# A change to a kernel

A Trainium2 kernel in raw Bass. Each change is traced through the code before it is run; then its result is given, and at the end why.

## The inputs

From the reference program:

~~~python
D_MODEL = 1024
BATCH = 1
SEQ = 1024
DEPTH = 1
RET_HEADS = 4
RET_DK = 128
RET_DV = 256
RET_CHUNK = 128
NSA_HEADS = 8
NSA_KV_GROUPS = 2
NSA_GROUP_HEADS = NSA_HEADS // NSA_KV_GROUPS
NSA_DK = 64
CMP_BLOCK = 32
CMP_STRIDE = 16
CMP_HIDDEN = 256
SEL_BLOCK = 64
SEL_TOPK = 8
WINDOW = 512
D_FF = 2816
CONV_W = 3
EPS = 1e-6
NEG = -1e30
FORCE = 1e9
IN_SIZES = (RET_HEADS * RET_DK, RET_HEADS * RET_DK, RET_HEADS * RET_DV, RET_HEADS * RET_DV,
            NSA_HEADS * NSA_DK,
            NSA_KV_GROUPS * NSA_DK, NSA_KV_GROUPS * NSA_DK, NSA_KV_GROUPS * NSA_DK,
            NSA_KV_GROUPS * NSA_DK, NSA_KV_GROUPS * NSA_DK, NSA_KV_GROUPS * NSA_DK,
            3 * NSA_HEADS, D_MODEL, D_MODEL)
N_IN = sum(IN_SIZES)
_first_inputs = first_inputs
_narrow_inputs = first_inputs
D_MIX = D_MODEL
D_RWKV = D_MIX // 2
D_S5 = D_MIX - D_RWKV
RWKV_HEAD = 64
N_RWKV_HEADS = D_RWKV // RWKV_HEAD
LORA_W = 64
LORA_A = 64
LORA_G = 128
S5_CH = 16
S5_STATE = 64
def setup_inputs(seed=0):
    out = dict(first_inputs(seed))
    for name, value in second_inputs(seed + 1).items():
        if name != "x":
            out[name + "_2"] = value
    return out
def setup_inputs(seed=0):
    import zlib
    import numpy as np
    out = dict(_drawn_inputs(seed))
    spreads = {}
    factors = {'cmp_b1_v': 3.581,
     'b_ada_2': 8.0,
     'rw_w2_2': 8.0,
     'rw_a0_2': 8.0,
     'rw_a2_2': 4.957,
     'rw_k_k_2': 23.07,
     'rw_k_a_2': 7.902,
     'rw_lnx_w_2': 32.166,
     'rw_lnx_b_2': 200.0,
     's5_a_re_2': 64.0,
     's5_a_im_2': 64.0,
     's5_log_dt_2': 64.0,
     's5_b_re_2': 64.0,
     's5_b_im_2': 64.0,
     's5_c_re_2': 64.0,
     's5_c_im_2': 64.0,
     's5_b_glu_2': 28.746,
     's5_gain_2': 24.631}
    for name, (base, spread) in spreads.items():
        noise = np.random.default_rng([zlib.crc32(name.encode()), seed]).standard_normal(out[name].shape)
        drawn = base * np.exp(spread * noise) if base else spread * noise
        out[name] = __import__('jax').numpy.asarray(drawn.astype(out[name].dtype))
    for name, factor in factors.items():
        out[name] = (out[name] * factor).astype(out[name].dtype)
    return out
~~~

## The kernel

This version passes the check below. Parts that the changes do not touch are left out, as marked.

~~~python
from contextlib import ExitStack, contextmanager
import numpy as np
import concourse.bass as bass
from concourse import mybir
P = 128
F32 = mybir.dt.float32
F32R = mybir.dt.float32r
ACT = mybir.ActivationFunctionType
ALU = mybir.AluOpType
AX = mybir.AxisListType.X
S = 1024
D = 1024
KD = D // P
NT = S // P
HALF = 512
NH = S // HALF
FT = 2816 // P
EPS = 1e-6
RQ, RK, RV, RG, NQ = 0, 4, 8, 16, 24
KCR, VCR, KS, VS, KW, VW, GA, GB, GATE = 28, 29, 30, 31, 32, 33, 34, 42, 50
N_PROJ = 51
GATE_COL = 4352
N_GATE = 24
RET_H, RET_DK, RET_DV = 4, 128, 256
NSA_H, NSA_G, NSA_D = 8, 2, 64
NC_PAD, N_CMP = 64, 63
CMP_LEN, CMP_STRIDE, CMP_HID = 32, 16, 256
N_BLK, SEL_K = 16, 8
# ... lines 29 to 36 left out
STEP = 8
# ... lines 38 to 44 left out
    def at(self, name, kib, shape, dtype=F32):
        return self.nc.alloc_sbuf_tensor_at(name, shape, dtype, offset=ARENA + int(kib * KB))
@contextmanager
def phase(nc, names, banks=()):
    with ExitStack() as ctx:
        sems = {n: nc.alloc_semaphore(name=f"{n}_{nc.next_id()}") for n in names.split()}
# ... lines 51 to 53 left out
        nc.clear_and_free_semaphores(list(sems.values()))
        nc.all_engine_barrier()
class Steps:
    def __init__(self, eng, sem, base=0):
        self.eng, self.sem, self.base, self.n = eng, sem, base, 0
    def do(self, ins):
        self.n += 1
        ins.then_inc(self.sem, 1)
        return ins
    def wait(self):
        self.eng.wait_ge(self.sem, self.base + self.n)
    def link(self, ins):
        self.do(ins)
        self.wait()
def both(names):
    return " ".join(f"{n}{b}" for n in names.split() for b in range(2)) + " "
def repeat(eng, n, body, between=None):
    body(0)
    if between:
        between(eng)
    if n == 2:
        body(1)
    elif n > 2:
        with eng.Fori(1, n) as p:
            body(p)
def pairs(eng, n, body, between=None):
    def both_parities(p):
        for b in range(2):
            body(p, b)
# ... lines 83 to 89 stand in the diff
    names += "acc_read0 acc_read1 vector_step scalar_step stored0 stored1 loaded0 loaded1 epilogue_a0 epilogue_a1 epilogue_b0 epilogue_b1 " + extra
    names += RMS_SEMS if norm else ""
    banks = [(n, [P, NH, HALF], F32) for n in ("acc0", "acc1", "tot")[0:3 if norm else 2]]
    hi, lo = rhs
    last_unit = n_units + (1 if then is not None else 0)
    ready_units = 0 if first is None else 1
    def nth(u):
        return u // 2 + 1 - (ready_units if u % 2 == 0 else 0)
    assert then is None or n_units % 2 == 0
    with phase(nc, names, banks) as (block, s, ps):
        acc = [ps["acc0"], ps["acc1"]]
        if norm:
            norm.programs(block, s, ps["tot"], NORM_AT)
        @block.sync
        def _(sp):
            for u in range(ready_units, last_unit):
# ... lines 106 to 108 left out
                tiles, view = (KD, then) if u == n_units else (k_tiles, weight(u))
                sp.dma_start(raw[b][:, 0:tiles, :], view).then_inc(s[f"weight_loaded{b}"], 16)
        @block.gpsimd
        def _(pool):
            for u in range(ready_units, last_unit):
                b = u % 2
                tiles = KD if u == n_units else k_tiles
                pool.wait_ge(s[f"weight_loaded{b}"], 16 * nth(u))
                if u >= 2:
                    pool.wait_ge(s[f"products_done{b}"], u // 2)
                pool_high(nc, w_hi[b][:, 0:tiles, :], raw[b][:, 0:tiles, :], mem.one).then_inc(s[f"hi_done{b}"], 1)
                pool.wait_ge(s[f"hi_done{b}"], nth(u))
                nc.gpsimd.tensor_tensor(w_lo[b][:, 0:tiles, :], raw[b][:, 0:tiles, :], w_hi[b][:, 0:tiles, :],
# ... lines 122 to 127 stand in the diff
                b = u % 2
                if u >= ready_units:
                    pe.wait_ge(s[f"split_done{b}"], nth(u))
                if u >= 2:
                    pe.wait_ge(s[f"acc_read{b}"], u // 2)
                ready = (lambda k: norm.ready(pe, k)) if norm and u == 0 else None
                three_pass(nc, acc[b], w_hi[b], w_lo[b], hi, lo, k_tiles, ready=ready).then_inc(s[f"products_done{b}"], 1)
        epilogue(block, s, acc, ps)
def pool_high(nc, out, x, one):
    return nc.gpsimd.tensor_tensor(out, x, one.unsqueeze(2).broadcast_to(x.shape), ALU.mult)
def three_pass(nc, acc, w_hi, w_lo, hi, lo, k_tiles, w_cols=slice(0, P), ready=None):
    last = None
    for k in range(k_tiles):
        if ready:
            ready(k)
        last = tile_products(nc, acc, w_hi, w_lo, hi, lo, k, k_tiles, w_cols)
    return last
def tile_products(nc, acc, w_hi, w_lo, hi, lo, k, k_tiles, w_cols=slice(0, P), halves=NH):
    for i, (w, x) in enumerate(((w_hi, hi), (w_hi, lo), (w_lo, hi))):
        for t in range(halves):
            last = nc.tensor.matmul(acc[:, t, :], w[:, k, w_cols], x[:, k, t * HALF:(t + 1) * HALF],
                                    start=(k == 0 and i == 0), stop=(k == k_tiles - 1 and i == 2))
# ... lines 150 to 154 left out
PRM = {}
# ... lines 156 to 161 left out
ADA = 256
# ... lines 163 to 170 left out
class FirstTiles:
    def __init__(self, nc, mem, env, ins, gain):
        self.nc, self.env, self.ins = nc, env, ins
# ... lines 174 to 179 left out
        self.rows = [mem.at(f"prm_rows{r}", 193 + 0.5 * r, [P, P]) for r in range(PRM_ROWS)]
# ... lines 181 to 184 left out
    def load_identity(self, sp, s):
        sp.dma_start(self.env["ident"][:], self.ins["k_ident"]).then_inc(s["const_loaded"], 16)
# ... lines 187 to 191 left out
    def act_part(self, act, s, halves):
        nc, env, stats = self.nc, self.env, self.stats
        def square(i):
            act.wait_ge(s[f"x_in{i}"], 16)
            if i >= 2:
                act.wait_ge(s["inverted"], i - 1)
            nc.scalar.activation(self.square[i % 2][:], self.xin[i][:], ACT.Square, accum_out=stats[:, 0, i:i + 1]).then_inc(s["squared"], 1)
        def root(i):
            act.wait_ge(s["inverted"], i + 1)
# ... lines 201 to 205 left out
        def high(i):
# ... lines 207 to 218 left out
    def dve_part(self, dve, s, normed, rows_ps):
        nc, env, stats = self.nc, self.env, self.stats
        steps = Steps(dve, s["start_step"])
        def inverse(i):
            dve.wait_ge(s["squared"], i + 1)
            steps.link(nc.vector.tensor_scalar(stats[:, 1, i:i + 1], stats[:, 0, i:i + 1], 1.0 / D, EPS, ALU.mult, ALU.add))
            nc.vector.reciprocal(stats[:, 1, i:i + 1], stats[:, 1, i:i + 1]).then_inc(s["inverted"], 1)
        def diagonal(i):
# ... lines 227 to 231 left out
            nc.vector.tensor_scalar(self.diag[i % 2][:], env["ident"][:], stats[:, 2, i:i + 1], None, ALU.mult).then_inc(s["diag_done"], 1)
# ... lines 233 to 243 left out
        def low(i):
            c = slice(i * P, (i + 1) * P)
            dve.wait_ge(s["hi_done"], i + 1)
            nc.vector.tensor_tensor(env["lo"][:, :, c], self.mid[i % 2][:], env["hi"][:, :, c], ALU.subtract).then_inc(s["lo_done"], 1)
# ... lines 248 to 263 left out
    def turn_raw(self, pe, s, halves, i):
        nc, ident = self.nc, self.env["ident"]
# ... lines 266 to 284 left out
    def turn_rows(self, pe, s, rows_ps):
        nc, ident = self.nc, self.env["ident"]
# ... lines 287 to 292 left out
def rms_programs(nc, mem, env, block, s, tot, name, at, tails, act_middle=None, ready_sums=None):
    xT, ones, ident = env["xT"], env["ones"], env["ident"]
# ... lines 295 to 326 left out
        steps = Steps(dve, s["norm_step"])
# ... lines 328 to 347 left out
class SplitNorm:
    pool_unit = 1
    def __init__(self, nc, mem, env, name, gain=None, scale=None, shift=None, sums=None):
        self.nc, self.mem, self.env, self.name, self.gain, self.scale, self.shift = nc, mem, env, name, gain, scale, shift
        self.sums = sums
    def programs(self, block, s, tot, at, act_middle=None):
        nc, prm, xT, gain, scale, shift = self.nc, self.env["prm"], self.env["xT"], self.gain, self.scale, self.shift
        hi = self.env["hi"]
# ... lines 356 to 379 left out
    def first_low(self, dve):
        nc, hi, lo = self.nc, self.env["hi"], self.env["lo"]
# ... lines 382 to 384 left out
    def pool_part(self, pool):
        nc, hi, lo = self.nc, self.env["hi"], self.env["lo"]
# ... lines 387 to 394 left out
class TwoNorms(SplitNorm):
    def programs(self, block, s, tot, other, at):
        nc, prm, xT, hi = self.nc, self.env["prm"], self.env["xT"], self.env["hi"]
        ones, ident = self.env["ones"], self.env["ident"]
# ... lines 399 to 403 left out
        first, second = compact[:, 0:NT], compact[:, NT:2 * NT]
# ... lines 405 to 460 left out
def norm_out(nc, mem, env, name, gain, out, sums):
    xT, prm, ident, ones = env["xT"], env["prm"], env["ident"], env["ones"]
    diag = [mem.at(f"{name}_diag{k}", 104 + 0.5 * k, [P, P]) for k in range(KD)]
    compact = mem.at(f"{name}_compact", 110, [P, NT])
    rows = [mem.at(f"{name}_rows{i}", 128 + 4 * i, [P, D]) for i in range(NT)]
    o = out.rearrange("a (i p) d -> (a i) p d", p=P)
    TURNS = 3
    banks = [("tot", [P, HALF], F32)] + [(f"turn{b}", [P, KD, P], F32) for b in range(TURNS)]
# ... lines 469 to 513 left out
def residual_gemm(nc, mem, env, name, weight, rhs, k_tiles, first, sums, xsave, gate=None, norm=None):
    xT, prm = env["xT"], env["prm"]
    sq = mem.at(f"{name}_sq", 202.5, [P, S])
    def epilogue(block, s, acc, ps):
# ... lines 518 to 550 left out
    gemm(nc, mem, name, KD, k_tiles, weight, rhs, epilogue, extra="square_done sum_done x_kept " + (norm.SEMS if norm else ""), first=first,
         norm=norm)
# ... lines 553 to 560 left out
    first = list(range(FT))
# ... lines 562 to 583 left out
def feed_forward(nc, mem, env, name, up, down, kind, norm, sums, spill, xsave, gate=None, w_ada=None):
    xT, prm, ident, ones = env["xT"], env["prm"], env["ident"], env["ones"]
# ... lines 586 to 1060 left out
            steps = Steps(dve, s["vector_step"])
# ... lines 1062 to 1271 left out
def projections_and_retention(nc, mem, env, w_in, projT, Y, s5d, N_, selT, ocmp, then, ins):
    prm, ident, hi, lo = env["prm"], env["ident"], env["hi"], env["lo"]
    N = len(PROJ_UNITS)
# ... lines 1275 to 1279 left out
    at = 104
# ... lines 1281 to 1288 left out
    on = [mem.at(f"ret_on{q}", 183 + q, [P, RET_DV]) for q in range(2)]
# ... lines 1290 to 1299 left out
    rows = mem.at("s5_rows", 172, [GP, 3, P])
# ... lines 1301 to 1330 left out
    bias = mem.at("cmp_bias", 190, [P, NSA_H, NC_PAD])
# ... lines 1332 to 1334 left out
    before = mem.at("cmp_before", 196, [P, N_BLK, N_BLK])
# ... lines 1336 to 1339 left out
    small = mem.at("cmp_small", 206.3125, [P, 4, NSA_H])
# ... lines 1341 to 1353 left out
    banks = [("acc0", [P, NH, HALF], F32), ("acc1", [P, NH, HALF], F32), ("tot", [P, NH, HALF], F32), ("turn", [P, HALF], F32), ("s5", [P, HALF], F32)]
    with phase(nc, names, banks) as (block, s, ps):
# ... lines 1356 to 1373 left out
        sc = side[:].rearrange("p (h c) -> p h c", c=NC_PAD)
# ... lines 1375 to 1506 left out
            def split(u):
                b = u % 2
                pool.wait_ge(s[f"weight_loaded{b}"], 16 * (u // 2 + 1))
                if u >= 2:
                    pool.wait_ge(s[f"products_done{b}"], u // 2)
                pool_high(nc, w_hi[b][:], raw[b][:], mem.one).then_inc(s[f"weight_high{b}"], 1)
                pool.wait_ge(s[f"weight_high{b}"], u // 2 + 1)
                nc.gpsimd.tensor_tensor(w_lo[b][:], raw[b][:], w_hi[b][:], ALU.subtract).then_inc(s[f"weight_split{b}"], 1)
# ... lines 1515 to 1870 left out
        def _(dve):
            steps = Steps(dve, s["vector_step"])
# ... lines 1873 to 1992 left out
            def s5_input_factors():
                wide = lambda v: v.unsqueeze(2).broadcast_to([P, GP, S5_C])
                t0, t1 = (x[:, :, 0:S5_C] for x in ct)
# ... lines 1996 to 2002 left out
            def s5_inputs(q):
# ... lines 2004 to 2011 left out
                t0, t1 = (x[:, :, 0:STEP, :] for x in tmp)
# ... lines 2013 to 2062 left out
            def s5_turns(known):
# ... lines 2064 to 2066 left out
                t0, t1 = (x[:, :, 0:n] for x in ct)
# ... lines 2068 to 2096 left out
            def copy_gates():
                nc.vector.memset(pg[:], 0.0).then_inc(s["pg_cleared"], 1)
                dve.wait_ge(s["gates_turned"], 1)
                nc.vector.tensor_copy(N_["gates"][:], gate_ps).then_inc(s["gates_copied"], 1)
            wide = [P, NSA_H, NC_PAD]
            def tile_softmax(i):
                dve.wait_ge(s["scores_done"], i + 1)
                dve.wait_ge(s["bias_in"], 16 * (i + 1))
                tt(e[:], sc, bias[:], ALU.add).then_inc(s["scores_taken"], 1)
                dve.wait_ge(s["scores_taken"], i + 1)
                steps.link(nc.vector.tensor_reduce(small[:, 0, :], e[:], AX, ALU.max))
                tt(e[:], e[:], small[:, 0, :].unsqueeze(2).broadcast_to(wide), ALU.subtract).then_inc(s["exp_in"], 1)
                dve.wait_ge(s["exp_done"], i + 1)
# ... lines 2110 to 2140 left out
            def tile_output(i):
                dve.wait_ge(s["o_done"], i + 1)
                if i > 0:
                    dve.wait_ge(s["o_stored"], 16 * i)
                gates = N_["gates"][:, i, 0:NSA_H].unsqueeze(2).broadcast_to([P, NSA_H, NSA_D])
                tt(o_tile[:].rearrange("p (h d) -> p h d", d=NSA_D), side[:].rearrange("p (h d) -> p h d", d=NSA_D),
                   gates, ALU.mult).then_inc(s["o_taken"], 1)
            def copy_values(n):
# ... lines 2149 to 2152 left out
                dst = (N_["vs"], N_["vw"])[j]
                nc.vector.tensor_copy(dst[:, 4 * half:4 * half + 4, :].rearrange("p i c -> p (i c)"), side[:]).then_inc(s["vrow_copied"], 1)
# ... lines 2155 to 2217 left out
class SplitTiles:
    pool_unit = 1
    def __init__(self, nc, x, hi, lo):
        self.nc, self.x, self.hi, self.lo = nc, x, hi, lo
    def programs(self, block, s, tot, at):
        nc, x, hi, lo = self.nc, self.x, self.hi, self.lo
# ... lines 2224 to 2229 left out
        def _(dve):
            for k in range(KD):
                dve.wait_ge(s["hi_done"], k + 1)
                nc.vector.tensor_tensor(lo[:, k, :], x(k), hi[:, k, :], ALU.subtract).then_inc(s["lo_done"], 1)
# ... lines 2234 to 2237 left out
def load_queries(nc, sp, qh, projT, selT, ins, h, sem):
    sp.dma_start(qh[0:NSA_D], projT[h * NSA_D + NQ * P:(h + 1) * NSA_D + NQ * P, :]).then_inc(sem, 16)
    sp.dma_start(qh[NSA_D:NSA_D + N_BLK], selT[h // 4 * N_BLK:(h // 4 + 1) * N_BLK, :]).then_inc(sem, 16)
    sp.dma_start(qh[NSA_D + N_BLK:NSA_D + N_KROWS], ins["k_alibi"][h]).then_inc(sem, 16)
def split_queries(nc, steps, one, qh, q_high, q_low):
    low, blk = slice(0, NSA_D), slice(NSA_D, NSA_D + N_KROWS)
    for half in (low, slice(NSA_D, P)):
        steps.link(nc.gpsimd.tensor_tensor(q_high[half], qh[low], one[low].broadcast_to([NSA_D, S]), ALU.mult))
# ... lines 2246 to 2252 stand in the diff
        self.N, self.projT, self.selT, self.ins = N, projT, selT, ins
        self.one = mem.one
        self.raw = [mem.at(f"nsa_kraw{j}", 168 + 8 * j, [P, NSA_G, S]) for j in range(2)]
    def programs(self, block, s, tot, at):
        super().programs(block, s, tot, at)
        nc, N, raw, projT, ins = self.nc, self.N, self.raw, self.projT, self.ins
        rows = NSA_D + N_KROWS
        low = slice(0, NSA_D)
        @block.gpsimd
        def _(pool):
            for j, t in enumerate((KS, KW)):
# ... lines 2264 to 2270 stand in the diff
        @block.scalar
        def _(act):
            act.wait_ge(s["lo_done"], KD)
            for j, (both_parts, blk) in enumerate(((N["ks_both"], N["ks_blk"]), (N["kw_both"], N["kw_blk"]))):
                act.wait_ge(s["keys_in"], 64)
                nc.scalar.activation(both_parts[low], raw[j][low], ACT.Copy).then_inc(s["keys_high"], 1)
                nc.scalar.activation(blk[0:rows], raw[j][0:rows], ACT.Copy).then_inc(s["keys_rest"], 1)
        @block.vector
        def _(dve):
            for j, both_parts in enumerate((N["ks_both"], N["kw_both"])):
                dve.wait_ge(s["keys_high"], j + 1)
                nc.vector.tensor_tensor(both_parts[NSA_D:P], raw[j][low], both_parts[low], ALU.subtract).then_inc(s["keys_rest"], 1)
    def pool_part(self, pool):
        N, s = self.N, self.s
# ... lines 2285 to 2291 stand in the diff
        ks_blk=mem.at("nsa_ks_blk", 144, [P, NSA_G, S], F32R),
        kw_both=mem.at("nsa_kw_both", 152, [P, NSA_G, S], F32R),
        kw_blk=mem.at("nsa_kw_blk", 160, [P, NSA_G, S], F32R),
        vs=mem.at("nsa_vs", 36, [P, NT, P]),
        vw=mem.at("nsa_vw", 187, [P, NT, P]),
        gates=mem.at("nsa_gates", 205.5625, [P, NT, N_GATE]),
# ... lines 2298 to 2322 stand in the diff
    NG = len(GROUPS)
    before.append(NG)
    with phase(nc, names, banks) as (block, s, ps):
        def groups_of(j, parity=None):
            return [n for n in range(before[j], before[j + 1]) if parity is None or n % 2 == parity]
# ... lines 2328 to 2434 stand in the diff
                for n in groups_of(j, 0):
                    copy_group(act, n, lambda o, x: nc.scalar.activation(o, x, ACT.Copy))
                if j + 2 < NJ:
                    exps(j + 2)
# ... lines 2439 to 2469 stand in the diff
            for j in range(NJ):
                if j + 1 < NJ:
                    weight(j + 1)
                if j + 2 < NJ:
# ... lines 2474 to 2482 stand in the diff
        mbuf = mem.at(f"{name}_other", 200, [P, S])
    st = [mem.at(f"{name}_stage{b}", (128 if store is not None else 92) + 4 * b, [P, S]) for b in range(2)]
    halves = lambda x: x.rearrange("p (h t) -> p h t", h=NH)
    def epilogue(block, s, acc, ps):
        @block.scalar
        def _(act):
            def body(p, b):
                u = 2 * p + b
                act.wait_ge(s[f"acc_read{b}"], p)
                act.dma_start(gbuf[b][:], gate[bass.ds(u * P, P), :]).then_inc(s[f"loaded{b}"], 16)
                act.wait_ge(s[f"loaded{b}"], 16 * p + 16)
                nc.scalar.activation(gbuf[b][:], gbuf[b][:], ACT.Sigmoid).then_inc(s[f"epilogue_a{b}"], 1)
                if store is not None:
                    act.wait_ge(s[f"acc_read{b}"], p + 1)
                    act.dma_start(store[bass.ds(u * P, P), :], st[b][:]).then_inc(s[f"stored{b}"], 16)
                else:
                    act.wait_ge(s["merged"], u)
                    act.dma_start(mbuf[:], other[bass.ds(u * P, P), :]).then_inc(s[f"stored{b}"], 16)
            pairs(act, KD, body)
            for b in range(2):
                act.wait_ge(s[f"stored{b}"], 16 * (KD // 2))
        @block.vector
        def _(dve):
            def body(p, b):
                u = 2 * p + b
                dve.wait_ge(s[f"products_done{b}"], p + 1)
                if store is not None:
                    dve.wait_ge(s[f"stored{b}"], 16 * p)
                dve.wait_ge(s[f"epilogue_a{b}"], p + 1)
                nc.vector.tensor_tensor(halves(st[b][:]), acc[b][:], halves(gbuf[b][:]), ALU.mult).then_inc(s[f"acc_read{b}"], 1)
                if store is None:
                    m_hi, m_lo = split
                    tile = lambda x: x[:, bass.ds(u, 1), :].rearrange("p k t -> p (k t)")
                    dve.wait_ge(s[f"acc_read{b}"], p + 1)
                    dve.wait_ge(s[f"stored{b}"], 16 * p + 16)
                    nc.vector.tensor_tensor(st[b][:], st[b][:], mbuf[:], ALU.add).then_inc(s["merged"], 1)
                    dve.wait_ge(s["merged"], u + 1)
                    nc.vector.tensor_scalar(tile(m_hi), st[b][:], 1.0, None, ALU.mult).then_inc(s[f"epilogue_b{b}"], 1)
                    dve.wait_ge(s[f"epilogue_b{b}"], p + 1)
                    nc.vector.tensor_tensor(tile(m_lo), st[b][:], tile(m_hi), ALU.subtract).then_inc(s["vector_step"], 1)
                    dve.wait_ge(s["vector_step"], u + 1)
            pairs(dve, KD, body)
    return epilogue
# ... lines 2526 to 2550 left out
    at, count = {}, {b: 0 for b in RWKV_BANKS}
# ... lines 2552 to 2624 left out
def rwkv(nc, mem, env, zT, rw, ins, then, channel):
    prm, ident, hi, lo, xT = env["prm"], env["ident"], env["hi"], env["lo"], env["xT"]
    T, NL = RWKV_TILES, RWKV_LEVELS
    at = rwkv_bank_uses()
    GT, H, ST, eyew = (mem.at(f"rw_{n}", 4 * i, [P, 16, L]) for i, n in enumerate(("GT", "H", "ST", "eyew")))
    rh = mem.at("rw_rh", 16, [P, S])
    Y = [mem.at(f"rw_y{b}", 20 + 4 * b, [P, S]) for b in range(2)]
# ... lines 2632 to 2653 left out
    rows = [slice(0, L), slice(L, P)]
# ... lines 2655 to 2660 left out
    banks = [(n, [P, 2, HALF], F32) for n in "XWPQ"]
    with phase(nc, names, banks) as (block, s, ps):
        X, W, PB, QB = (ps[n] for n in "XWPQ")
# ... lines 2664 to 2691 left out
        def _(pe):
# ... lines 2693 to 2890 left out
            def gates(f):
# ... lines 2892 to 3064 left out
                nc.scalar.activation(tile_of(hi, f), Y[f % 2][:], ACT.Copy).then_inc(s["high"], 1)
# ... lines 3066 to 3132 left out
            steps = Steps(pool, s["pool_step"])
# ... lines 3134 to 3186 left out
            nc.gpsimd.tensor_tensor(w_lo[:], raw[:], w_hi[:], ALU.subtract).then_inc(s["weight_split"], 1)
# ... lines 3188 to 3190 left out
            st = Steps(dve, s["vector_step"])
# ... lines 3192 to 3396 left out
def projections2_and_s5(nc, mem, env, w_in2, proj2T, uperm, yperm, xsave, gated, gate_rs, s5d, sums, rw, ins):
    prm, hi, lo, xT = env["prm"], env["hi"], env["lo"], env["xT"]
    units = list(range(UU, N_PROJ2)) + [ZLO, ZG] + list(range(ZLO))
    opened = {ZLO: rw["lora"], ZG: rw["glo"]}
    N, NU, NG = N_PROJ2 + 4, N_PROJ2 - UU, 4
# ... lines 3402 to 3433 left out
    norm = TwoNorms(nc, mem, env, "norm_mix2", gain=PRM["norm_final"], scale=ADA + 8, shift=ADA, sums=sums)
# ... lines 3435 to 3442 left out
    banks = [("acc0", [P, NH, HALF], F32), ("acc1", [P, NH, HALF], F32), ("tot", [P, NH, HALF], F32), ("zy", [P, NH, HALF], F32)]
    with phase(nc, names, banks) as (block, s, ps):
# ... lines 3445 to 3487 left out
        def _(pool):
            def split(u):
                b = u % 2
                pool.wait_ge(s[f"weight_loaded{b}"], 16 * (u // 2 + 1))
                if u >= 2:
                    pool.wait_ge(s[f"products_done{b}"], u // 2)
                n = tiles_of(u)
                pool_high(nc, w_hi[b][:, 0:n, :], raw[b][:, 0:n, :], mem.one).then_inc(s[f"weight_high{b}"], 1)
                pool.wait_ge(s[f"weight_high{b}"], u // 2 + 1)
                nc.gpsimd.tensor_tensor(w_lo[b][:, 0:n, :], raw[b][:, 0:n, :], w_hi[b][:, 0:n, :], ALU.subtract).then_inc(s[f"weight_split{b}"], 1)
# ... lines 3498 to 3545 left out
                nc.tensor.transpose(tot[0:NT, 1, 0:P], compact[:], env["ident"][:]).then_inc(s["gate_turned"], 1)
# ... lines 3547 to 3549 left out
                    last = nc.tensor.matmul(tot[:, h, c:c + P], env["ident"][0:NT, i:i + 1].broadcast_to([NT, P]), row[:], start=True, stop=True)
# ... lines 3551 to 3580 left out
        def _(act):
            rows = yperm.rearrange("(g o c) j m -> o j c g m", o=2, c=S5_C)
            def store(u):
# ... lines 3584 to 3587 left out
                if u < NU:
                    nc.scalar.activation(permuted(b, 0), in_chunks(b, 0), ACT.Copy).then_inc(s[f"acc_half{b}"], 1)
                    dst = uperm.rearrange("r j m -> r (j m)")[u * P:(u + 1) * P, :]
                else:
                    if u == NU:
                        act.wait_ge(s["rest_done"], 1)
                    dst = opened.get(t, stage[b])[:]
                    nc.scalar.activation(dst.rearrange("p (h t) -> p h t", h=NH), acc[b][:], ACT.Identity,
                                         scale=rest[:, t:t + 1]).then_inc(s[f"acc_half{b}"], 1)
                    dst = proj2T[t * P:(t + 1) * P, :]
# ... lines 3598 to 3613 left out
            def gate(u):
# ... lines 3615 to 3662 left out
        def _(dve):
            steps = Steps(dve, s["vector_step"])
# ... lines 3665 to 3746 left out
            nc.vector.reciprocal(compact[:], compact[:]).then_inc(s["gate_inverse"], 1)
            read(N - 1)
class GatedTiles:
    SEMS = "x_back0 x_back1 gated_scaled "
    pool_unit = 1
    def __init__(self, nc, mem, env, gated, gate_rs, xsave):
        self.nc, self.env, self.gated, self.gate_rs, self.xsave = nc, env, gated, gate_rs, xsave
# ... lines 3754 to 3758 left out
    def programs(self, block, s, tot, at):
        nc, prm, hi, lo, zz, rs, xT = self.nc, self.env["prm"], self.env["hi"], self.env["lo"], self.zz, self.rs, self.env["xT"]
# ... lines 3761 to 3769 left out
        def _(dve):
            for k in range(4):
# ... lines 3772 to 3775 left out
                nc.vector.tensor_tensor(lo[:, 4 + k, :], zz[:, k, :], hi[:, 4 + k, :], ALU.subtract).then_inc(s["lo_done"], 1)
# ... lines 3777 to 3839 left out
def build(nc, ins, out):
    mem = Memory(nc)
    env = dict(
        xT=mem.at("xT", 0, [P, KD, S]),
        prm=mem.at("prm", 32, [P, PRM_COLS]),
        ident=mem.at("ident", 34, [P, P]),
        ones=mem.at("ones", 35, [P, P]),
        hi=mem.at("h_hi", 40, [P, KD, S], F32R),
        lo=mem.at("h_lo", 72, [P, KD, S], F32R),
    )
    mem.one = env["ones"][:, 0:1]
    mem.weights = [[mem.at(f"{n}{b}", at + 4 * b, [P, KD, P], F32 if n == "raw" else F32R) for b in range(2)]
                   for n, at in (("raw", 104), ("whi", 112), ("wlo", 120))]
    h = (env["hi"], env["lo"])
    scratch = lambda name, shape: nc.dram_tensor(name, shape, F32, kind="Internal").ap()
    projT = scratch("projT", [N_PROJ * P, S])
    proj2T = scratch("proj2T", [N_PROJ2 * P, S])
    yaT = scratch("yaT", [D, S])
    ocmp = scratch("ocmp", [P, NT, NSA_H * NSA_D])
    selT = scratch("selT", [NSA_G * N_BLK, S])
# ... lines 3860 to 3866 left out
    s5d = dict(vin=scratch("s5_vin", [P, GP, 2, P]), wc=scratch("s5_wc", [P, 2, GP, STEP + 1, S5_C]),
               tab=scratch("s5_tab", [P, 3, GP, NCK]), kall=scratch("s5_kall", [S5_C, S5_G, STEP, S5_C]))
    w_in = ins["w_in"].rearrange("a (k p) n -> (a p) k n", p=P)
# ... lines 3870 to 3879 stand in the diff
         gated_epilogue(nc, mem, "nsa_out", projT[GB * P:(GB + KD) * P, :], other=yaT, split=merged), extra="merged ", first=0, then=columns(ins["w_out"], KD)(0))
    sums, sums_g = (mem.at(f"square_sums{i}", (36, 202.5)[i], [P, S]) for i in range(2))
    residual_gemm(nc, mem, env, "mix_out", columns(ins["w_out"], KD), merged, KD, 0, sums, xmid)
    up = ins["w_up"].rearrange("a (k p) n -> (a p) k n", p=P)
    rows = lambda w: (lambda f: w.rearrange("a (f p) n -> f (a p) n", p=P)[f])
# ... lines 3885 to 3892 left out
    residual_gemm(nc, mem, env, "mix2_out", columns(ins["w_out_2"], KD), h, KD, 0, sums, xmid, gate=ADA + 16, norm=channel)
    up2 = [ins[n].rearrange("a (k p) n -> (a p) k n", p=P) for n in ("ffn_w_gate_2", "ffn_w_up_2")]
    feed_forward(nc, mem, env, "ffn2", lambda i, f: up2[i][:, :, f * P:f * P + P], rows(ins["ffn_w_down_2"]), "silu",
                 (None, ADA + 32, ADA + 24), [(None, sums)], spill, xmid, gate=ADA + 40)
# ... lines 3897 to 3909 left out
~~~

## The check

Each version is built for the chip and then run in the instruction-level simulator with its race detector on. The run must end, and the outputs must be finite and agree with the reference within bounds. A version can fail by a data race, a semaphore race, a deadlock, NaN or inf, wrong values, a read of memory that it has not written, or a refusal by the build. The simulator fills memory that was never written with NaN and refuses most reads of bytes that still belong to an earlier tile. The race detector takes semaphore waits and drains, with what follows from them, as order. Queue order serves between TensorE's matmuls and transposes, except in the row-tile case below; on another engine it does not order a compute instruction's write after an earlier compute instruction's read, whatever the distance. It also counts as data races, when nothing orders them, two engines on one PSUM bank and 32-partition quadrant, reads included; two matmuls from different row tiles of one tiling mode into one bank and quadrant; and two Pool instructions in which different Q7 cores both read or both write the same 16 partitions, the cores being counted from each operand's start partition. A wait on an engine's compute instruction covers its earlier compute instructions. Most reads of SBUF or PSUM bytes last written under another tensor's name are refused, padding included.

## Change 1, to the kernel above

~~~diff
--- before.py
+++ after.py
@@ -83,7 +83,7 @@
     repeat(eng, n // 2, both_parities, between)
     if n % 2:
         body(n // 2, 0)
-def gemm(nc, mem, name, n_units, k_tiles, weight, rhs, epilogue, extra="", norm=None, first=None, then=None):
+def gemm(nc, mem, name, n_units, k_tiles, weight, rhs, epilogue, extra="", norm=None, first=None, then=None, after=None):
     order = (1, 0) if first == 1 else (0, 1)
     raw, w_hi, w_lo = ([x[b] for b in order] for x in mem.weights)
     names = "weight_loaded0 weight_loaded1 hi_done0 hi_done1 split_done0 split_done1 products_done0 products_done1 "
@@ -122,6 +122,8 @@
                                         ALU.subtract).then_inc(s[f"split_done{b}"], 1)
                 if norm and u == norm.pool_unit:
                     norm.pool_part(pool)
+            if after:
+                after(pool)
         @block.tensor
         def _(pe):
             for u in range(n_units):
@@ -2246,7 +2248,7 @@
     steps.link(nc.gpsimd.tensor_tensor(q_low[blk], qh[blk], one[blk].broadcast_to([N_KROWS, S]), ALU.mult))
     return nc.gpsimd.tensor_tensor(q_low[low], qh[low], q_high[low], ALU.subtract)
 class SplitTilesAndKeys(SplitTiles):
-    SEMS = "keys_in keys_high keys_rest edges_in query_in query_step query_split "
+    SEMS = "keys_in keys_high keys_rest edges_in query_in query_step query_split second_in second_step second_split "
     pool_unit = 5
     def __init__(self, nc, mem, x, hi, lo, N, projT, selT, ins):
         super().__init__(nc, x, hi, lo)
@@ -2264,7 +2266,7 @@
                 k = projT[t * P:(t + 1) * P, :].rearrange("(g d) t -> d g t", d=NSA_D)
                 pool.dma_start(raw[j][low], k).then_inc(s["keys_in"], 16)
                 pool.dma_start(raw[j][NSA_D:rows], ins[("k_krows", "k_wrows")[j]]).then_inc(s["keys_in"], 16)
-            load_queries(nc, pool, N["qh"][0], projT, self.selT, ins, 0, s["query_in"])
+            load_queries(nc, pool, N["qh"], projT, self.selT, ins, 0, s["query_in"])
             pool.dma_start(N["edges"][:], ins["k_edges"]).then_inc(s["edges_in"], 16)
             pool.dma_start(N["eye"][:], ins["k_ident"]).then_inc(s["edges_in"], 16)
             pool.wait_ge(s["edges_in"], 32)
@@ -2285,7 +2287,15 @@
         pool.wait_ge(s["query_in"], 48)
         pool.wait_ge(s["keys_rest"], 4)
         steps = Steps(pool, s["query_step"])
-        split_queries(self.nc, steps, self.one, N["qh"][0], N["q_high"][0], N["q_low"][0]).then_inc(s["query_split"], 1)
+        split_queries(self.nc, steps, self.one, N["qh"], N["q_high"][0][0], N["q_low"][0][0]).then_inc(s["query_split"], 1)
+        load_queries(self.nc, pool, N["q_raw"][0][1], self.projT, self.selT, self.ins, 1, s["second_in"])
+    def second_queries(self, pool):
+        N, s = self.N, self.s
+        pool.wait_ge(s["query_split"], 1)
+        pool.wait_ge(s["second_in"], 48)
+        steps = Steps(pool, s["second_step"])
+        split_queries(self.nc, steps, self.one, N["q_raw"][0][1], N["q_high"][0][1], N["q_low"][0][1]).then_inc(s["second_split"], 1)
+        pool.wait_ge(s["second_split"], 1)
 def nsa_buffers(mem):
     return dict(
         ks_both=mem.at("nsa_ks_both", 136, [P, NSA_G, S], F32R),
@@ -2298,25 +2308,28 @@
         edges=mem.at("nsa_edges", 184, [P, 2 * P], F32R),
         eye=mem.at("nsa_eye", 185, [P, P], F32R),
         o=mem.at("nsa_o", 56, [P, NT, NSA_H * NSA_D]),
-        qh=[mem.at(f"att_q{b}", (200, 128)[b], [P, S]) for b in range(2)],
-        q_high=[mem.at(f"att_q_high{b}", 168 + 4 * b, [P, S], F32R) for b in range(2)],
-        q_low=[mem.at(f"att_q_low{b}", 176 + 4 * b, [P, S], F32R) for b in range(2)],
+        qh=mem.at("att_q", 200, [P, S]),
+        q_high=[[mem.at(f"att_q_high{e}{b}", at + 4 * b, [P, S], F32R) for b in range(2)] for e, at in enumerate((168, 88))],
+        q_low=[[mem.at(f"att_q_low{e}{b}", at + 4 * b, [P, S], F32R) for b in range(2)] for e, at in enumerate((176, 96))],
+        q_raw=[[mem.at(f"att_q_raw{e}{b}", at + 4 * b, [P, S]) for b in range(2)] for e, at in enumerate((176, 96))],
     )
 def nsa_attend(nc, mem, env, N, projT, selT, ocmp, then, ins):
     ident, hi, lo = env["ident"], env["hi"], env["lo"]
-    qh, q_high, q_low = N["qh"], N["q_high"], N["q_low"]
-    prob = [mem.at(f"att_prob{r}", 108 + 8 * r, [P, S]) for r in range(2)]
-    probT = [mem.at(f"att_probT{r}", 124 + 8 * r, [P, NT, P]) for r in range(2)]
-    small = [mem.at(f"att_small{r}", 204 + 0.5 * r, [P, 4]) for r in range(2)]
+    q_raw, q_high, q_low = N["q_raw"], N["q_high"], N["q_low"]
+    prob = [mem.at(f"att_prob{b}", 108 + 8 * b, [P, S]) for b in range(2)]
+    probT = [mem.at(f"att_probT{i}", at, [P, NT, P]) for i, at in enumerate((124, 132, 192, 196))]
+    small = [mem.at(f"att_small{b}", 204 + 0.5 * b, [P, 4]) for b in range(2)]
     raw, w_hi, w_lo = (x[0][:, 0:4, :] for x in mem.weights)
-    names = both("q_in q_split scores_done max_done exp_done inverted scaled grouped group_copied o_done o_read") + "o_in0 o_in1 o_in2 o_in3 o_in4 o_in5 o_in6 o_in7 vector_step pool_step weight_loaded weight_high weight_split"
-    banks = [(f"sc{r}", [P, S], F32) for r in range(2)] + [(f"{n}{r}", [P, HALF], F32) for n in ("pt", "ob") for r in range(2)]
-    JOBS = [(h, i, r) for h in range(NSA_H) for i in range(NT) for r in range(2)]
-    NJ, PER_HEAD = len(JOBS), 2 * NT
+    NP = NSA_H // 2
+    names = both("scores_done max_done exp_done inverted scaled grouped group_copied o_done o_read q_in q_split")
+    names += "o_in0 o_in1 o_in2 o_in3 o_in4 o_in5 o_in6 o_in7 vector_step pool_step weight_loaded weight_high weight_split"
+    banks = [(f"sc{b}", [P, S], F32) for b in range(2)] + [(f"{n}{b}", [P, HALF], F32) for n in ("pt", "ob") for b in range(2)]
+    JOBS = [(p, b, i, r) for p in range(NP) for i in range(NT) for r in range(2) for b in range(2)]
+    NJ, PER_PAIR = len(JOBS), 4 * NT
     first = lambda i, r: 0 if r == 0 else max(0, i - WINDOW // P)
     tiles = lambda i, r: i + 1 - first(i, r)
     GROUPS, before = [], []
-    for j, (h, i, r) in enumerate(JOBS):
+    for j, (p, b, i, r) in enumerate(JOBS):
         before.append(len(GROUPS))
         for g in range(-(-tiles(i, r) // 4)):
             GROUPS.append((j, 4 * g, min(4, tiles(i, r) - 4 * g)))
@@ -2328,107 +2341,108 @@
         @block.sync
         def _(sp):
             sp.dma_start(raw, then).then_inc(s["weight_loaded"], 16)
-            for h in range(1, NSA_H):
-                p, b = divmod(h, 2)
-                before_it = p - 1 + b
-                if before_it > 0:
-                    sp.wait_ge(s[f"q_split{b}"], before_it)
-                load_queries(nc, sp, qh[b], projT, selT, ins, h, s[f"q_in{b}"])
-                if h == 1:
+            for p in range(1, NP):
+                for b in range(2):
+                    if p > 1:
+                        sp.wait_ge(s[f"q_split{b}"], p - 1)
+                        sp.wait_ge(s[f"scores_done{b}"], PER_PAIR // 2 * (p - 1))
+                    load_queries(nc, sp, q_raw[p % 2][b], projT, selT, ins, 2 * p + b, s[f"q_in{b}"])
+                if p == 1:
                     for i in range(NT):
                         sp.dma_start(N["o"][:, i, :], ocmp[:, i, :]).then_inc(s[f"o_in{i}"], 16)
         @block.gpsimd
         def _(pool):
             steps = Steps(pool, s["pool_step"])
-            def split(h):
-                p, b = divmod(h, 2)
-                pool.wait_ge(s[f"q_in{b}"], 48 * (p + b))
-                if p > 0:
-                    pool.wait_ge(s["scores_done1"], NT * (h - 1))
-                split_queries(nc, steps, mem.one, qh[b], q_high[b], q_low[b]).then_inc(s[f"q_split{b}"], 1)
-            split(1)
+            def split(p, b):
+                pool.wait_ge(s[f"q_in{b}"], 48 * p)
+                if p > 1:
+                    pool.wait_ge(s[f"scores_done{b}"], PER_PAIR // 2 * (p - 1))
+                split_queries(nc, steps, mem.one, q_raw[p % 2][b], q_high[p % 2][b], q_low[p % 2][b]).then_inc(s[f"q_split{b}"], 1)
             pool.wait_ge(s["weight_loaded"], 16)
             pool_high(nc, w_hi, raw, mem.one).then_inc(s["weight_high"], 1)
             pool.wait_ge(s["weight_high"], 1)
             nc.gpsimd.tensor_tensor(w_lo, raw, w_hi, ALU.subtract).then_inc(s["weight_split"], 1)
-            for h in range(2, NSA_H):
-                split(h)
+            for p in range(1, NP):
+                for b in range(2):
+                    split(p, b)
         @block.tensor
         def _(pe):
             def scores(j):
-                h, i, r = JOBS[j]
-                p, b = divmod(h, 2)
-                if i == 0 and h > 0:
-                    pe.wait_ge(s[f"q_split{b}"], p + b)
-                pe.wait_ge(s[f"exp_done{r}"], j // 2)
+                p, b, i, r = JOBS[j]
+                if i == 0 and r == 0 and p > 0:
+                    pe.wait_ge(s[f"q_split{b}"], p)
+                pe.wait_ge(s[f"exp_done{b}"], j // 2)
                 n, f, rows = tiles(i, r) * P, first(i, r) * P, NSA_D + N_KROWS
                 both_parts, high = (N["ks_both"], N["ks_blk"]) if r == 0 else (N["kw_both"], N["kw_blk"])
                 q = slice(i * P, (i + 1) * P)
                 for c in range(0, n, HALF):
                     w = min(HALF, n - c)
-                    out, k = ps[f"sc{r}"][:, c:c + w], slice(f + c, f + c + w)
+                    out, k = ps[f"sc{b}"][:, c:c + w], slice(f + c, f + c + w)
                     edge, diagonal = n > WINDOW and r == 1 and c == 0, c + w == n
-                    nc.tensor.matmul(out, q_low[b][0:rows, q], high[0:rows, p // 2, k], start=True, stop=False, skip_group_check=True)
-                    last = nc.tensor.matmul(out, q_high[b][:, q], both_parts[:, p // 2, k], start=False, stop=not (edge or diagonal), skip_group_check=True)
+                    nc.tensor.matmul(out, q_low[p % 2][b][0:rows, q], high[0:rows, p // 2, k], start=True, stop=False, skip_group_check=True)
+                    last = nc.tensor.matmul(out, q_high[p % 2][b][:, q], both_parts[:, p // 2, k], start=False, stop=not (edge or diagonal), skip_group_check=True)
                     if edge:
                         last = nc.tensor.matmul(out[:, 0:P], N["eye"][:], N["edges"][:, P:2 * P], start=False, stop=True, skip_group_check=True)
                     if diagonal:
                         last = nc.tensor.matmul(out[:, w - P:w], N["eye"][:], N["edges"][:, 0:P], start=False, stop=True, skip_group_check=True)
-                last.then_inc(s[f"scores_done{r}"], 1)
+                last.then_inc(s[f"scores_done{b}"], 1)
             def turns(j):
-                r = JOBS[j][2]
-                pe.wait_ge(s[f"scaled{r}"], j // 2 + 1)
+                b = j % 2
+                pe.wait_ge(s[f"scaled{b}"], j // 2 + 1)
                 for n in groups_of(j):
                     _, t0, nt = GROUPS[n]
                     pe.wait_ge(s[f"group_copied{n % 2}"], n // 2)
                     for t in range(nt):
-                        last = nc.tensor.transpose(ps[f"pt{n % 2}"][:, t * P:(t + 1) * P], prob[r][:, (t0 + t) * P:(t0 + t + 1) * P], ident[:])
+                        last = nc.tensor.transpose(ps[f"pt{n % 2}"][:, t * P:(t + 1) * P], prob[b][:, (t0 + t) * P:(t0 + t + 1) * P], ident[:])
                     last.then_inc(s[f"grouped{n % 2}"], 1)
-            def values(j):
-                h, i, r = JOBS[j]
-                p, b = divmod(h, 2)
-                for n in groups_of(j):
+            def values(m):
+                p, _, i, r = JOBS[2 * m]
+                for n in groups_of(2 * m) + groups_of(2 * m + 1):
                     pe.wait_ge(s[f"group_copied{n % 2}"], n // 2 + 1)
-                out = ps[f"ob{i % 2}"][b * NSA_D:(b + 1) * NSA_D, 0:P]
+                out = [ps[f"ob{i % 2}"][b * NSA_D:(b + 1) * NSA_D, 0:P] for b in range(2)]
                 if r == 0:
-                    if h == 0:
+                    if p == 0:
                         pe.wait_ge(s[f"o_in{i}"], 16)
-                    pe.wait_ge(s[f"o_read{i % 2}"], h * (NT // 2) + i // 2)
-                    nc.tensor.matmul(out, N["o"][:, i, h * NSA_D:(h + 1) * NSA_D], ident[:], start=True, stop=False)
+                    pe.wait_ge(s[f"o_read{i % 2}"], p * (NT // 2) + i // 2)
+                    for b in range(2):
+                        h = 2 * p + b
+                        nc.tensor.matmul(out[b], N["o"][:, i, h * NSA_D:(h + 1) * NSA_D], ident[:], start=True, stop=False)
                 v = N["vs"] if r == 0 else N["vw"]
                 cols = slice(p // 2 * NSA_D, (p // 2 + 1) * NSA_D)
                 for t in range(tiles(i, r)):
-                    last = nc.tensor.matmul(out, v[:, first(i, r) + t, cols], probT[r][:, t, :],
-                                            start=False, stop=(r == 1 and t == tiles(i, r) - 1))
-                last.then_inc(s[f"o_done{r}"], 1)
+                    end = t == tiles(i, r) - 1
+                    for b in range(2):
+                        last = nc.tensor.matmul(out[b], v[:, first(i, r) + t, cols], probT[(2 * m + b) % 4][:, t, :],
+                                                start=False, stop=(r == 1 and end))
+                        if end:
+                            last.then_inc(s[f"o_done{b}"], 1)
             scores(0)
             scores(1)
             for j in range(NJ):
                 if j + 2 < NJ:
                     scores(j + 2)
                 turns(j)
-                if j > 0:
-                    values(j - 1)
-            values(NJ - 1)
+                if j > 1 and j % 2 == 0:
+                    values(j // 2 - 1)
+            values(NJ // 2 - 1)
         def copy_group(eng, n, op):
             j, t0, nt = GROUPS[n]
-            r = JOBS[j][2]
             eng.wait_ge(s[f"grouped{n % 2}"], n // 2 + 1)
-            if j >= 2:
-                eng.wait_ge(s[f"o_done{r}"], j // 2)
-            dst = probT[r][:, t0:t0 + nt, :].rearrange("p t c -> p (t c)")
+            if j >= 4:
+                eng.wait_ge(s[f"o_done{j % 2}"], j // 2 - 1)
+            dst = probT[j % 4][:, t0:t0 + nt, :].rearrange("p t c -> p (t c)")
             op(dst, ps[f"pt{n % 2}"][:, 0:nt * P]).then_inc(s[f"group_copied{n % 2}"], 1)
         @block.scalar
         def _(act):
             def exps(j):
-                h, i, r = JOBS[j]
-                act.wait_ge(s[f"max_done{r}"], j // 2 + 1)
+                p, b, i, r = JOBS[j]
+                act.wait_ge(s[f"max_done{b}"], j // 2 + 1)
                 if j >= 2:
                     n = before[j - 1] - 1
                     act.wait_ge(s[f"grouped{n % 2}"], n // 2 + 1)
                 n = tiles(i, r) * P
-                nc.scalar.activation(prob[r][:, 0:n], ps[f"sc{r}"][:, 0:n], ACT.Exp, bias=small[r][:, 0:1],
-                                     accum_out=small[r][:, 1:2]).then_inc(s[f"exp_done{r}"], 1)
+                nc.scalar.activation(prob[b][:, 0:n], ps[f"sc{b}"][:, 0:n], ACT.Exp, bias=small[b][:, 0:1],
+                                     accum_out=small[b][:, 1:2]).then_inc(s[f"exp_done{b}"], 1)
             exps(0)
             exps(1)
             for j in range(NJ):
@@ -2439,31 +2453,31 @@
         @block.vector
         def _(dve):
             def maxima(j):
-                h, i, r = JOBS[j]
-                dve.wait_ge(s[f"scores_done{r}"], j // 2 + 1)
-                dve.wait_ge(s[f"exp_done{r}"], j // 2)
-                nc.vector.tensor_reduce(small[r][:, 0:1], ps[f"sc{r}"][:, 0:tiles(i, r) * P], AX, ALU.max, negate=True).then_inc(s[f"max_done{r}"], 1)
+                p, b, i, r = JOBS[j]
+                dve.wait_ge(s[f"scores_done{b}"], j // 2 + 1)
+                dve.wait_ge(s[f"exp_done{b}"], j // 2)
+                nc.vector.tensor_reduce(small[b][:, 0:1], ps[f"sc{b}"][:, 0:tiles(i, r) * P], AX, ALU.max, negate=True).then_inc(s[f"max_done{b}"], 1)
             steps = Steps(dve, s["vector_step"])
             def weight(j):
-                h, i, r = JOBS[j]
-                dve.wait_ge(s[f"exp_done{r}"], j // 2 + 1)
-                dve.wait_ge(s[f"scaled{r}"], j // 2)
-                nc.vector.reciprocal(small[r][:, 2:3], small[r][:, 1:2]).then_inc(s[f"inverted{r}"], 1)
-                gate = (1 + r) * NSA_H + h
+                p, b, i, r = JOBS[j]
+                dve.wait_ge(s[f"exp_done{b}"], j // 2 + 1)
+                dve.wait_ge(s[f"scaled{b}"], j // 2)
+                nc.vector.reciprocal(small[b][:, 2:3], small[b][:, 1:2]).then_inc(s[f"inverted{b}"], 1)
+                gate = (1 + r) * NSA_H + 2 * p + b
                 n = tiles(i, r) * P
-                dve.wait_ge(s[f"inverted{r}"], j // 2 + 1)
-                nc.vector.tensor_scalar(prob[r][:, 0:n], prob[r][:, 0:n], small[r][:, 2:3], N["gates"][:, i, gate:gate + 1],
-                                        ALU.mult, ALU.mult).then_inc(s[f"scaled{r}"], 1)
-            def output(j):
-                h, i, r = JOBS[j]
-                p, b = divmod(h, 2)
+                dve.wait_ge(s[f"inverted{b}"], j // 2 + 1)
+                nc.vector.tensor_scalar(prob[b][:, 0:n], prob[b][:, 0:n], small[b][:, 2:3], N["gates"][:, i, gate:gate + 1],
+                                        ALU.mult, ALU.mult).then_inc(s[f"scaled{b}"], 1)
+            def output(m):
+                p, _, i, r = JOBS[2 * m]
                 if r == 0:
                     return
-                dve.wait_ge(s["o_done1"], j // 2 + 1)
-                rows, c = slice(b * NSA_D, (b + 1) * NSA_D), slice(i * P, (i + 1) * P)
-                out = ps[f"ob{i % 2}"][rows, 0:P]
-                steps.link(nc.vector.tensor_copy(hi[rows, p, c], out))
-                nc.vector.tensor_tensor(lo[rows, p, c], out, hi[rows, p, c], ALU.subtract).then_inc(s[f"o_read{i % 2}"], 1)
+                for b in range(2):
+                    dve.wait_ge(s[f"o_done{b}"], m + 1)
+                c = slice(i * P, (i + 1) * P)
+                out = ps[f"ob{i % 2}"][:, 0:P]
+                steps.link(nc.vector.tensor_copy(hi[:, p, c], out))
+                nc.vector.tensor_tensor(lo[:, p, c], out, hi[:, p, c], ALU.subtract).then_inc(s[f"o_read{i % 2}"], 1)
             maxima(0)
             maxima(1)
             weight(0)
@@ -2474,9 +2488,9 @@
                     maxima(j + 2)
                 for n in groups_of(j, 1):
                     copy_group(dve, n, lambda o, x: nc.vector.tensor_copy(o, x))
-                if j > 0:
-                    output(j - 1)
-            output(NJ - 1)
+                if j > 2 and j % 2 == 1:
+                    output((j - 3) // 2)
+            output(NJ // 2 - 1)
 def gated_epilogue(nc, mem, name, gate, store=None, other=None, split=None):
     gbuf = [mem.at(f"{name}_gate{b}", 192 + 4 * b, [P, S]) for b in range(2)]
     if store is None:
@@ -3870,10 +3884,10 @@
     Y = [mem.at(f"ret_Y{h}", 136 + 8 * h, [P, 2, S]) for h in range(RET_H)]
     N = nsa_buffers(mem)
     projections_and_retention(nc, mem, env, w_in, projT, Y, s5d, N, selT, ocmp, columns(ins["w_ret_o"], KD)(0), ins)
+    keys = SplitTilesAndKeys(nc, mem, lambda k: Y[k // 2][:, k % 2, :], env["hi"], env["lo"], N, projT, selT, ins)
     gemm(nc, mem, "ret_out", KD, KD, columns(ins["w_ret_o"], KD), h,
-         gated_epilogue(nc, mem, "ret_out", projT[GA * P:(GA + KD) * P, :], store=yaT),
-         norm=SplitTilesAndKeys(nc, mem, lambda k: Y[k // 2][:, k % 2, :], env["hi"], env["lo"], N, projT, selT, ins), first=1,
-         extra=SplitTilesAndKeys.SEMS)
+         gated_epilogue(nc, mem, "ret_out", projT[GA * P:(GA + KD) * P, :], store=yaT), norm=keys, first=1,
+         extra=SplitTilesAndKeys.SEMS, after=keys.second_queries)
     nsa_attend(nc, mem, env, N, projT, selT, ocmp, columns(ins["w_nsa_o"], 4)(0), ins)
     merged = (mem.at("merged_hi", 128, [P, KD, S], F32R), mem.at("merged_lo", 160, [P, KD, S], F32R))
     gemm(nc, mem, "nsa_out", KD, 4, columns(ins["w_nsa_o"], 4), h,
~~~

### Trace

1. The diff, hunk by hunk:
   - `gemm` gains `after`, called at the end of the Pool program.
   - `SEMS` gains `second_in second_step second_split`.
   - Head 0 loads into a single `N["qh"]`. `pool_part` also loads head 1 into `q_raw[0][1]`, and `second_queries` splits it.
   - `nsa_buffers` puts `q_high` at 168, 172, 88, 92, `q_low` at 176, 180, 96, 100, and `q_raw` on the bytes of `q_low`.
   - `nsa_attend` orders jobs (p, i, r, b), indexes `sc`, `prob` and `small` by b, and has four `probT` (124, 132, 192, 196).
   - `values` and `output` work per pair of jobs m. The call in `build` passes `after=keys.second_queries`.

2. Space in the attention phase, in KiB. `probT` is 8*128*4 B = 4 each: 124-128, 132-136, 192-196, 196-200. `prob` takes 108-112 and 116-120. The four-tile slices of slot 0 weights take 104-106, 112-114 and 120-122. Keys take 136-168, q set 0 takes 168-184, edges and eye 184-185.5, `vw` 187-191, `small` starts at 204, gates take 205.5625-206.3125. Nothing overlaps. The bytes 192-200 held `gbuf` in `ret_out`, so nothing live lies there.

3. Does q set 1 at 88-104 destroy live data? It covers `lo[:, 4:8]`. `ret_out` reads all of `lo`, but its phase ends in `nc.all_engine_barrier()`. `output` writes only `lo[:, p]` with p in 0..3, that is 72-88, and `nsa_out` has `k_tiles` 4. `N["o"]` is 56-72, above `hi[:, 3]`, which ends at 56. All are disjoint.

4. Head 1 in `ret_out`. The DMA into 180-184 lands on `nsa_kraw1` (176-184). Before it stands `pool.wait_ge(s["keys_rest"], 4)`. The increments are ACT 2 (after its `keys_high` reads) and DVE 2, so 4 means every reader of both raws is done. The split writes 172-176, in `nsa_kraw0`, later still. `second_in` gets three DMAs, 48, and is waited at 48. The last instruction is closed by `pool.wait_ge(s["second_split"], 1)`.

5. In-place split: `q_low[blk]` is written from `qh[blk]` on the same bytes, then `q_low[low]` from `qh[low]`. Could the second read meet another name? The first write touches partitions from 64 up and the read touches 0-63, last written by the DMA under `att_q_raw`. The reads for `q_high` precede and are linked. Each instruction reads and writes the same elements. By bytes, no foreign-name read occurs. Later `scores` reads `q_low[...][0:rows]`, all written under that name.

6. Pool cores. The halves instruction reads from partition 0 and writes from 64, so core numbering differs from a full-height write. `w_lo`, now just before `split(1, 0)`, has no own wait, but the first split instruction starts at 0 and its `link` wait covers earlier Pool work before the second. The last split instruction starts at 0 everywhere, as does the next one behind it. This holds for `second_queries` after the last `w_lo` too.

7. Query buffers in attention. PER_PAIR is 32, and each b has 16 score jobs per pair.
   - p=1: loads set 1, no waits needed; Pool waits 48.
   - p=2: SP waits `q_split` 1 and `scores_done` 16, all of pair 0 for that b, before loading onto `q_low[0][b]`; Pool waits 96 and 16.
   - p=3: `q_split` 2, `scores_done` 32, Pool 144.

   `q_in` cannot run ahead, because the load for p follows `q_split` p-1. PE waits `q_split{b}` >= p at i=0, r=0; later jobs of the pair follow on the same queue. Pair 0 was split before the barrier.

8. `probT` reuse. Job j uses slot j%4 and waits `o_done{j%2}` >= j//2-1. Job 4 waits 1, given by `values(0)`, which read slots 0 and 1. Job 7 waits `o_done1` >= 2, from `values(1)`. Job 127 waits 62, from `values(61)`, which read jobs 122 and 123. The slot (2m+b)%4 matches.

9. Could PE stall for ever? `values(m)` is issued at j=2m+2 after `turns(2m+2)`. Those turns need copies of group n-2, at latest from job 2m+1, whose copy needs `o_done` >= m-1, from `values(m-2)` at j=2m-2: issued earlier. `scores(j+2)` needs the exponential of job j, placed on ACT in trip j-2. DVE's `output(m)` sits at j=2m+3, after the copies of 2m+2 that PE needs. `values(m)` with r=0 needs `output(m-3)`, at DVE trip 2m-3. No cycle. Trips cover m=0..62, then the trailing calls do 63, on both engines.

10. `o_read`: one increment per (p, i), four per parity per pair. For p=1, i=2 the wait is 4+1=5: four of pair 0 and i=0 of pair 1. DVE waits both `o_done` at m+1 before reading the full bank `ob{i%2}`; PE meanwhile uses the other bank. One tensor input from PSUM in each DVE instruction is legal.

11. Two groups open in one `ob` bank: b=0 on partitions 0-63, b=1 on 64-127, both with `start=True`. The Trainium skill's PSUM page limits what `first_mm` clears to the written quadrants, so b=1's start clears quadrants 2 and 3 only and b=0's seed survives. Both use full-height contraction, hence different column tiles and one row tile. Whether the group check, not skipped here, tracks partitions is not printed.

12. `prob[b]`: `exps(j)` waits for the last group of job j-2 to be turned, `before[j-1] - 1`, same b. That follows `scaled`, so `small` is free too. `maxima` waits the previous exponential. `sc{b}` passes PE, DVE, ACT by `scores_done`, `max_done`, `exp_done`.

13. Values: gate column (1+r)*8+2p+b is head 2p+b; group p//2 equals h//4; rows b*64 of `hi[:, p]` match the former placing. Seeds wait `o_in{i}` in pair 0, and SP issues those loads after the unblocked p=1 loads.

14. Weighing: no fault is found. The riskiest new access is the load onto `q_low[p % 2][b]`, closed by the SP wait on `scores_done{b}` at `PER_PAIR // 2 * (p - 1)`. What remains open is the group check on interleaved halves of one bank and the name tracking of the in-place split. The forecast is a pass.

Verdict before the run: it passes the check (chance of passing: 85 in 100).

### Result

The version passed the check. It also gave the right result on a Trainium2 chip.

## Why change 1 passed

A near version failed with a semaphore race:

~~~text
SemaphoreRace: SP (I-8084) increments semaphore 118:q_in0_8042 from 48 to 64 and is not ordered after Pool (I-8106)'s wait for it >= 48, which can be met by SP (I-8071) (incremented it to 48) and also by this update: on hardware the wait may pass after either.
~~~

From that version to this one:

~~~diff
--- before.py
+++ after.py
@@ -2345,4 +2345,5 @@
                 for b in range(2):
                     if p > 1:
+                        sp.wait_ge(s[f"q_split{b}"], p - 1)
                         sp.wait_ge(s[f"scores_done{b}"], PER_PAIR // 2 * (p - 1))
                     load_queries(nc, sp, q_raw[p % 2][b], projT, selT, ins, 2 * p + b, s[f"q_in{b}"])
~~~

The easiest place to break is the query load in `nsa_attend`. SP adds to `q_in{b}` three times per pair, and Pool waits for `48 * p`. For p=2, SP refills `q_raw[0][b]`, and `scores_done{b}` >= 16 frees those bytes. That wait needs only pair 0's scores, which do not depend on Pool's split of pair 1. On its own it lets SP raise `q_in0` past 48 while Pool may still be waiting for 48.

The near version's message names this case: SP (I-8084) takes `q_in0` from 48 to 64, unordered with Pool (I-8106)'s wait for >= 48, which I-8071 was meant to meet. I-8084 is likely the first DMA of `load_queries` for p=2, b=0.

Here `sp.wait_ge(s[f"q_split{b}"], p - 1)` stands before the load. `q_split0` reaches 1 only by the last instruction of `split(1, 0)`, which Pool issues after passing its wait, so the later increments are ordered. At p=3, `scores_done` >= 32 shows only that pair 1 was split, while the wait for 96 belongs to pair 2; `q_split{b}` >= 2 covers it.

The rule is that an increment which a wait did not count must be ordered after that wait or after the increments that the wait counted. The message reports a breach of it. The DMA page gives the same danger for two DMAs in flight on one semaphore.

The trace in hindsight. The forecast was right. Step 7 decided it: "`q_in` cannot run ahead, because the load for p follows `q_split` p-1" is the property whose absence the near version's message reports. Its counts hold on recount: 16 score jobs per pair and b, Pool waits 48, 96 and 144, SP waits `q_split` 1 and 2. Step 14 names only the `scores_done{b}` wait for the riskiest load. That wait protects the bytes, while the `q_split{b}` wait protects the semaphore count. The result settles two open doubts for this code: the group check accepts the two halves open in one `ob` bank, and the name tracking accepts the in-place split over `q_raw` and `q_low`. The chip run was right too.

To carry over. When a loader runs ahead into a second buffer set on a cumulative DMA semaphore, check that each new increment follows the consumer's pass of its previous wait on that semaphore, or the increments which that wait counted, separately from the wait that frees the bytes.
